# A change to a kernel

A Trainium2 kernel in raw Bass. Each change is traced through the code before it is run; then its result is given, and at the end why.

## The inputs

From the reference program:

~~~python
D_MODEL = 2048
BATCH = 1
SEQ = 256
DEPTH = 1
DEC_BATCH = 8
DEC_SEQ = 1
PAST_LEN = 2048
PAGE_SIZE = 128
CONV_WIDTH = D_MODEL // 2
RET_WIDTH = D_MODEL - CONV_WIDTH
RET_HEADS = 8
RET_HEAD_DIM = RET_WIDTH // RET_HEADS
CONV_K = 3
RET_CHUNK = 128
ROPE_BASE = 10000.0
IN_WIDTH = 3 * CONV_WIDTH + 4 * RET_WIDTH
PEER_HEADS = 8
PEER_NKEYS = 128
PEER_N = PEER_NKEYS * PEER_NKEYS
PEER_QDIM = 256
PEER_HALF = PEER_QDIM // 2
PEER_TOPK = 16
PEER_TOKEN_BLOCK = 128
EPS = 1e-6
GN_EPS = 1e-5
kernel_name = "hymba_conv_retention_peer_step"
_drawn_inputs = setup_inputs
def setup_inputs(seed: int = 0) -> dict:
    key = jax.random.key(seed)
    ks = jax.random.split(key, 16)
    f32 = jnp.float32
    nrm = lambda k, s, sc: jax.random.normal(k, s, f32) * sc
    return {
        'x_prompt': nrm(ks[0], (BATCH, SEQ, D_MODEL), 1.0),
        'x_sample': nrm(ks[1], (DEC_BATCH, DEC_SEQ, D_MODEL), 1.0),
        'state_conv': nrm(ks[2], (DEPTH, DEC_BATCH, CONV_K - 1, CONV_WIDTH), 1.0),
        'state_ret': nrm(ks[3], (DEPTH, DEC_BATCH, RET_HEADS, RET_HEAD_DIM, RET_HEAD_DIM), 1.0),
        'norm_mix_g': 1.0 + nrm(ks[4], (DEPTH, D_MODEL), 0.02),
        'w_in': nrm(ks[5], (DEPTH, D_MODEL, IN_WIDTH), D_MODEL ** -0.5),
        'conv_w': nrm(ks[6], (DEPTH, CONV_K, CONV_WIDTH), CONV_K ** -0.5),
        'ret_gn_g': 1.0 + nrm(ks[7], (DEPTH, RET_WIDTH), 0.02),
        'ret_gn_b': nrm(ks[8], (DEPTH, RET_WIDTH), 0.02),
        'w_out': nrm(ks[9], (DEPTH, D_MODEL, D_MODEL), D_MODEL ** -0.5),
        'norm_ffn_g': 1.0 + nrm(ks[10], (DEPTH, D_MODEL), 0.02),
        'peer_w_q': nrm(ks[11], (DEPTH, D_MODEL, PEER_HEADS * PEER_QDIM), D_MODEL ** -0.5),
        'peer_sub_keys': nrm(ks[12], (DEPTH, PEER_HEADS, 2, PEER_NKEYS, PEER_HALF), PEER_HALF ** -0.5),
        'peer_u': nrm(ks[13], (DEPTH, PEER_N, D_MODEL), D_MODEL ** -0.5),
        'peer_v': nrm(ks[14], (DEPTH, PEER_N, D_MODEL), PEER_HEADS ** -0.5),
        'norm_final_g': 1.0 + nrm(ks[15], (D_MODEL,), 0.02),
    }
def setup_inputs(seed=0):
    import zlib
    import numpy as np
    out = dict(_drawn_inputs(seed))
    spreads = {}
    factors = {'ret_gn_g': 11.877, 'ret_gn_b': 12.096, 'norm_final_g': 20.664, 'norm_ffn_g': 12.939}
    for name, (base, spread) in spreads.items():
        noise = np.random.default_rng([zlib.crc32(name.encode()), seed]).standard_normal(out[name].shape)
        drawn = base * np.exp(spread * noise) if base else spread * noise
        out[name] = __import__('jax').numpy.asarray(drawn.astype(out[name].dtype))
    for name, factor in factors.items():
        out[name] = (out[name] * factor).astype(out[name].dtype)
    return out
~~~

## The kernel

This version passes the check below. Parts that the changes do not touch are left out, as marked.

~~~python
from contextlib import ExitStack, contextmanager
import numpy as np
import concourse.bass as bass
from concourse import mybir
F32 = mybir.dt.float32
F32R = mybir.dt.float32r
U32 = mybir.dt.uint32
BF16 = mybir.dt.bfloat16
ALU = mybir.AluOpType
ACT = mybir.ActivationFunctionType
AX = mybir.AxisListType
P = 128
D = 2048
NPROMPT, NSAMPLE = 256, 8
T = NPROMPT + NSAMPLE
CH = D // P
HEADS = 8
HD = 128
PAST = 2048
NK, TOPK = 128, 16
SETS = 2 * HEADS
PICKS = HEADS * TOPK
EPS, GN_EPS = 1e-6, 1e-5
HALF = 8
HCOLS = HALF * P
RING = 4
BANKS = 4
SQ_RING = 4
GROUP = 8
GROUPS = NK // GROUP
SPAN = 64
GB = 8
BATCHES = T // GB
STAGED = 3
BLOCKS = BATCHES // STAGED
# ... lines 36 to 41 left out
T_HEADS, T_CONV, T_OUT, T_Q = 4 * HEADS, 3 * HEADS, CH, SETS
W_CONV = T_HEADS
W_OUT = W_CONV + T_CONV
# ... lines 45 to 54 left out
FREED_U0 = (T_HEADS + T_CONV) // BANKS
# ... lines 56 to 83 left out
TOK = ((0, 128), (128, 128), (256, 8))
# ... lines 85 to 87 left out
CONSTS = {}
# ... lines 89 to 98 left out
def shape_constants():
# ... lines 100 to 107 left out
    half = HD // 2
# ... lines 109 to 129 left out
class Chain:
    def __init__(self, eng, sem):
        self.eng, self.sem, self.base, self.k = eng, sem, 0, 0
    def did(self, ins):
        ins.then_inc(self.sem, 1)
        self.k += 1
    def wait(self):
        self.eng.wait_ge(self.sem, self.base + self.k)
    @contextmanager
    def fori(self, lo, hi, per):
        base, k = self.base, self.k
        with self.eng.Fori(lo, hi) as i:
# ... lines 142 to 145 left out
def build(nc, halves, xT, conv_state, ret_state, norm_mix, conv_w, gn_g, gn_b, norm_ffn, keysT, norm_fin,
          consts, out_yT, out_conv, out_pret, out_sret):
    with ExitStack() as ctx:
        def sb(name, shape, dt=F32, scope=ctx):
            return scope.enter_context(nc.sbuf_tensor(name, shape, dt))
        def sem(name):
            return ctx.enter_context(nc.semaphore(name))
        raw = sb("raw", [P, RING, HALF, P])
        whi = sb("whi", [P, RING, HALF, P], F32R)
        wlo = sb("wlo", [P, RING, HALF, P], F32R)
        xhi = sb("xhi", [P, CH, T], F32R)
        xlo = sb("xlo", [P, CH, T], F32R)
        acc = sb("acc", [P, CH, T])
        keep = sb("keep", [P, KEEP])
        gains = sb("gains", [P, 3, CH])
        stats = sb("stats", [P, 3, T])
        meansq, rstd, newton = stats[:, 0], stats[:, 1], stats[:, 2]
        total = newton
        i1T = sb("i1T", [P, T, 2], BF16)
        i2T = sb("i2T", [P, T, 2], BF16)
        gate_parts = stats[:].rearrange("p a t -> p (a t)").bitcast(BF16)\
            .rearrange("p (n t d) -> p n t d", n=PARTS, d=2)
# ... lines 168 to 176 stand in the diff
        qT = sb("qT", [P, T], F32, mix)
        swapped = sb("swapped", [P, T], F32, mix)
        rot = sb("rot", [P, T], F32, mix)
        v_tok = sb("v_tok", [P, 2, P], F32, mix)
        k_tok = sb("k_tok", [P, 2, P], F32, mix)
        vs_tok = sb("vs_tok", [NSAMPLE, P], F32, mix)
        ks_tok = sb("ks_tok", [NSAMPLE, P], F32, mix)
        v_diag = sb("v_diag", [NSAMPLE, NSAMPLE, P], F32, mix)
        scored = sb("scored", [P, 2, P], F32, mix)
        qx = sb("qx", [P, P], F32, mix)
        state1 = sb("state1", [P, P], F32, mix)
        state2 = sb("state2", [P, P], F32, mix)
        s_old = sb("s_old", [P, NSAMPLE, P], F32, mix)
        s_new = sb("s_new", [P, NSAMPLE, P], F32, mix)
        oT = sb("oT", [P, T], F32, mix)
        dev = sb("dev", [P, T], F32, mix)
        gnorm = sb("gnorm", [P, T], F32, mix)
        silu = sb("silu", [P, T], F32, mix)
        gn = sb("gn", [P, 2, HEADS], F32, mix)
        cw = sb("cw", [P, HEADS, 3], F32, mix)
        hcs = sb("hcs", [P, T], F32, mix)
        up = sb("up", [P, 2 + NPROMPT], F32, mix)
        us = sb("us", [P, 3, NSAMPLE], F32, mix)
        sconv = sb("sconv", [P, HEADS, 2, NSAMPLE], F32, mix)
        conv_out = sb("conv_out", [P, HEADS, 2 + 2 * NSAMPLE], F32, mix)
        yv = sb("yv", [P, T], F32, mix)
# ... lines 203 to 233 left out
        sc = carve(2, 2, NK)
# ... lines 235 to 275 left out
        bank = [ctx.enter_context(nc.psum_tensor(f"bank{b}", [P, 512], F32)) for b in range(8)]
        ones, ident, iota = (keep[:, CONSTS[n][0]:sum(CONSTS[n])] for n in ("ones", "ident", "iota"))
# ... lines 278 to 281 left out
        hi_done = sem("hi_done")
        lo_done = sem("lo_done")
        half_used = sem("half_used")
        bank_free = [sem(f"bank_free{b}") for b in range(BANKS)]
        keep_in = sem("keep_in")
        consts_in = sem("consts_in")
# ... lines 288 to 293 stand in the diff
        sq_ready = sem("sq_ready")
        sq_used = sem("sq_used")
        sq_summed = sem("sq_summed")
        sum_done = sem("sum_done")
        ms_ready = sem("ms_ready")
        root_ready = sem("root_ready")
        norm_ready = sem("norm_ready")
# ... lines 301 to 316 left out
        y_ready = sem("y_ready")
        x1_ready = sem("x1_ready")
        q_ready = sem("q_ready")
        sc_done = sem("sc_done")
        sc_ready = sem("sc_ready")
# ... lines 322 to 356 left out
        def wait_gates(eng, half):
            for i in range(2):
                eng.wait_ge(gates_stored[i], 16 * stored_of((half + 1) * BLOCKS, i))
# ... lines 360 to 365 left out
        def v_tile(g):
            last = isinstance(g, int) and g == GROUPS - 1
            return W_MAIN + g * TILES_ROUND + (0 if last else GROUP)
        @block.sync
        def _(sp):
            def x_block(c):
                sp.dma_start(acc[:, 4 * c:4 * c + 4, :], xT[:, 4 * c:4 * c + 4, :]).then_inc(x_in[c], 16)
            def first_half(s):
                sp.dma_start(raw[:, s], halves[s]).then_inc(raw_full[s], 16)
            sp.dma_start(gains[:, 0, :], norm_mix).then_inc(gain_in, 16)
# ... lines 376 to 406 left out
            for b in range(CH // 2):
                sp.wait_ge(y_out, b + 1)
                sp.dma_start(out_yT[:, 2 * b:2 * b + 2, :], acc[:, 2 * b:2 * b + 2, :]).then_inc(stored, 16)
# ... lines 410 to 413 left out
        def _(pool):
            pool.wait_ge(x_in[3], 16)
            pool.dma_start(tables[:], consts[:, KEEP:NCONST]).then_inc(consts_in, 16)
            for i, g in ((1, norm_ffn), (2, norm_fin)):
                pool.dma_start(gains[:, i, :], g).then_inc(consts_in, 16)
# ... lines 419 to 434 left out
            pool.wait_ge(y_ready, 2 * HEADS)
# ... lines 436 to 441 left out
            pool.wait_ge(sc_ready, SETS)
            for h in range(HEADS):
                pool.dma_start(packed[h * NSAMPLE:(h + 1) * NSAMPLE], samp[0:NSAMPLE, h]).then_inc(packed_in, 16)
            pool.wait_ge(packed_done, 1)
            for h in range(HEADS):
                rows = slice(h * NSAMPLE, (h + 1) * NSAMPLE)
                pool.dma_start(picks[0:NSAMPLE, :, 2, h], pkpicks[rows]).then_inc(unpacked_in, 16)
            def store_gates(b):
                half, i = b // BLOCKS, stage_of(b)
# ... lines 451 to 462 left out
        def _(act):
            def hi_half(r, off):
                s = off % RING
                act.wait_ge(raw_full[s], 16 * (r + off // RING + 1))
                if not (isinstance(r, int) and RING * r + off < RING):
                    act.wait_ge(half_used, RING * r + off - (RING - 1))
                nc.scalar.copy(whi[:, s], raw[:, s]).then_inc(hi_done, 1)
            def ahead(r, k):
                hi_half(r, 2 * k + 2)
                hi_half(r, 2 * k + 3)
            def tile_done(r, k):
                act.wait_ge(half_used, RING * r + 2 * k + 2)
            def squares_of(c, n, src):
                if not (isinstance(n, int) and n < CH + 2):
                    act.wait_ge(sq_used, n - 1)
                nc.scalar.activation(pair[:, c % 2], src, ACT.Square).then_inc(sq_ready, 1)
            def root(n):
                act.wait_ge(ms_ready, n)
                nc.scalar.activation(rstd, meansq, ACT.Abs_reciprocal_sqrt).then_inc(root_ready, 1)
            def load_root(n):
                nc.scalar.activation(warm[:, n + 1:n + 2], warm[:, 0:1], ACT.Abs_reciprocal_sqrt)
# ... lines 484 to 497 stand in the diff
                    hi_half(0, 1)
            def first_squares():
                hi_half(0, 2)
                hi_half(0, 3)
                for c in range(CH):
                    if c >= SQ_RING:
                        act.wait_ge(sq_used, c - SQ_RING + 1)
                    nc.scalar.activation(squares[:, c % SQ_RING], acc[:, c, :], ACT.Square).then_inc(sq_ready, 1)
                    if c == HALF - 1:
# ... lines 507 to 509 left out
                root(1)
                ahead(0, 3)
            def head(h):
                r, first = h * 2, isinstance(h, int) and h == 0
                tiles, att, norm = steps_of(h)
                if first:
                    first_squares()
                elif tiles:
                    ahead(r, 0)
                if att:
                    act.wait_ge(turned, h)
                    nc.scalar.copy(v_tok[:], bank[4][:, 0:2 * P].rearrange("p (c e) -> p c e", c=2))
                    nc.scalar.copy(vs_tok[:], bank[4][0:NSAMPLE, 2 * P:3 * P]).then_inc(tok_ready, 1)
# ... lines 523 to 526 left out
                if att:
                    act.wait_ge(st_done, h)
                    nc.scalar.copy(state1[:], bank[7][:, 0:P]).then_inc(s1_ready, 1)
                if tiles:
# ... lines 531 to 534 left out
                    if not first:
                        ahead(r, 2)
                if att:
                    act.wait_ge(o_done, h)
                    nc.scalar.copy(oT[:], bank[6][:, 0:T]).then_inc(o_ready, 1)
                    act.wait_ge(bank_free[3], h)
                    nc.scalar.activation(silu[:], silu[:], ACT.Silu).then_inc(silu_done, 1)
                if tiles:
                    tile_done(r, 2)
                    act.wait_ge(rot_ready, h * 2 + 1)
                    swap(2)
                    if not first:
                        ahead(r, 3)
# ... lines 548 to 552 left out
            with act.Fori(2, HEADS) as h:
                head(h)
            for h in range(HEADS, HEADS + 2):
                head(h)
            load_root(1)
            r0 = W_CONV // 2
            with act.Fori(0, HEADS // 4) as i:
                for j in range(4):
                    for n in range(3):
# ... lines 562 to 581 stand in the diff
                for k in range(4):
                    ahead(r0 + i * 2, k)
                    tile_done(r0 + i * 2, k)
                    first = isinstance(i, int) and i == 0
                    if not (first and k < 2):
                        act.wait_ge(sc_done, i * 4 + k - 1)
# ... lines 588 to 593 stand in the diff
            scores_out(SETS - 1, (SETS - 1) % 2)
            def gelu_out(r, k, g):
                tile_done(r, k)
                b = k % BANKS
                nc.scalar.activation(hid[:, slot_of(g, k)], bank[b][:, 0:T].unsqueeze(1), ACT.Gelu)\
                    .then_inc(bank_free[b], 1)
            def stage_out(n):
                act.wait_ge(gb_used, n + 1)
                b, t0 = n // STAGED, n % STAGED * GB
                i = stage_of(b)
                if t0 == 0 and stored_of(b, i):
                    act.wait_ge(gates_stored[i], 16 * stored_of(b, i))
                nc.scalar.copy(stages[i][:, :, t0:t0 + GB], bank[4 + n % 2][:].rearrange("p (t a) -> p a t", t=GB))\
# ... lines 607 to 610 left out
            for n in range(LEAD_TILES):
                r, k = C_LEAD // 2, n
                ahead(r, k)
                if n == EXP_AT:
                    act.wait_ge(gate_shift, 1)
                    nc.scalar.activation(pexp[:, 0:2], pshift[:, 0:2], ACT.Exp)
                    nc.scalar.activation(pexp[0:NSAMPLE, 2], pshift[0:NSAMPLE, 2], ACT.Exp).then_inc(gate_exp, 1)
# ... lines 618 to 624 left out
            def weigh_hi(g, j, freed, buf):
                for k in (2 * j, 2 * j + 1):
# ... lines 627 to 629 left out
                    nc.scalar.copy(expanded(buf)[0][:, k:k + 1], hid[:, slot_of(g, k)]).then_inc(wh_ready, 1)
# ... lines 631 to 657 left out
            for c in range(CH):
                if c % 2 == 0 and c // 2 < GROUP - 1:
                    ahead(r, c // 2)
                act.wait_ge(bank_free[c % BANKS],
# ... lines 662 to 667 left out
        def _(pe):
            def half(r, off, out, mh, ml, start, stop, waits=()):
                s = off % RING
                pe.wait_ge(lo_done, RING * r + off + 1)
                for c in range(HALF):
                    for sem_, need in (waits[c] if c in waits else ()):
                        pe.wait_ge(sem_, need)
                    nc.tensor.matmul(out, whi[:, s, c], mh[c], start=start and c == 0, stop=False)
                    nc.tensor.matmul(out, whi[:, s, c], ml[c], start=False, stop=False)
                    mm = nc.tensor.matmul(out, wlo[:, s, c], mh[c], start=False, stop=stop and c == HALF - 1)
                mm.then_inc(half_used, 1)
            def out_free(o4, off):
                if o4 is None or isinstance(o4, int) and BANKS * o4 + off < BANKS:
                    return
                pe.wait_ge(bank_free[off % BANKS], o4 + off // BANKS)
            def tile(r, k, o4, off, hi_, lo_, waits=({}, {}), between=None):
                out_free(o4, off)
                b = bank[off % BANKS][:, 0:T]
                half(r, 2 * k, b, [hi_[:, c, :] for c in range(HALF)], [lo_[:, c, :] for c in range(HALF)],
                     True, False, waits[0])
                if between:
                    between()
                half(r, 2 * k + 1, b, [hi_[:, HALF + c, :] for c in range(HALF)],
                     [lo_[:, HALF + c, :] for c in range(HALF)], False, True, waits[1])
            def sum_over_partitions(n):
                if n == 1:
                    pe.wait_ge(keep_in, 16)
                    pe.wait_ge(sq_used, CH)
                else:
                    pe.wait_ge(sq_used, n * CH)
                nc.tensor.matmul(bank[7][:, 0:T], ones, total, start=True, stop=True).then_inc(sum_done, 1)
            def norm_waits(base):
                return tuple({c: [(norm_ready, base + (s * HALF + c) // 2 + 1)] for c in range(0, HALF, 2)}
                             for s in range(2))
            def turn(p):
# ... lines 703 to 710 left out
                for t in range(2):
                    mm = nc.tensor.matmul(bank[6][:, t * P:(t + 1) * P], kT[:, t * P:(t + 1) * P],
                                          qT[:, t * P:(t + 1) * P], start=True, stop=True)
                mm.then_inc(turned, 1)
            def states(p):
# ... lines 716 to 721 left out
                for t in range(2):
                    mm = nc.tensor.matmul(bank[4 + t][:], ks_tok[:], v_diag[:, 4 * t:4 * t + 4, :],
                                          start=True, stop=True)
                mm.then_inc(st_done, 1)
            def outputs(p):
# ... lines 727 to 731 left out
                for b in range(NSAMPLE):
                    mm = nc.tensor.matmul(bank[6][:, NPROMPT + b:NPROMPT + b + 1], s_new[:, b],
                                          qT[:, NPROMPT + b:NPROMPT + b + 1], start=True, stop=True)
                mm.then_inc(o_done, 1)
# ... lines 736 to 739 left out
                pe.wait_ge(dsq_ready, p + 1)
                nc.tensor.matmul(bank[7][:, 0:T], ones, gnorm[:], start=True, stop=True).then_inc(var_done, 1)
            def head(h):
                r, first = h * 2, isinstance(h, int) and h == 0
                tiles, att, _ = steps_of(h)
                for k, part in enumerate((turn, states, outputs, mean)):
# ... lines 746 to 752 stand in the diff
            for h in range(2):
                head(h)
            with pe.Fori(2, HEADS) as h:
                head(h)
# ... lines 757 to 763 stand in the diff
                    w = ({}, {})
                    if first and k == 0:
# ... lines 766 to 776 stand in the diff
                    pe.wait_ge(sc_ready, j - 1)
                for t, (t0, n) in enumerate(TOK):
                    mm = nc.tensor.matmul(bank[4 + b][0:n, t * NK:(t + 1) * NK], qs[:, b, t0:t0 + n],
                                          keys_sb[:, j, :], start=True, stop=True)
                mm.then_inc(sc_done, 1)
            def query_tiles(i):
                first = isinstance(i, int) and i == 0
                for k in range(4):
                    w = norm_waits(CH // 2) if first and k == 0 else ({}, {})
                    if first:
                        pe.wait_ge(x1_ready, CH - BANKS + k + 1)
                    else:
# ... lines 789 to 802 stand in the diff
            score(SETS - 1, (SETS - 1) % 2)
            def batch(n, e):
                pe.wait_ge(gb_ready, n + 1)
                if not (isinstance(n, int) and n < 2):
                    pe.wait_ge(gb_out, n - 1)
                for t in range(GB):
                    o = bank[4 + e][:, t * SPAN:(t + 1) * SPAN]
                    for part in range(PARTS):
                        mm = nc.tensor.matmul(o, onehot2[:, e, t], gated1[:, e, part, t],
                                              start=part == 0, stop=part == PARTS - 1)
                mm.then_inc(gb_used, 1)
            for k in range(GROUP):
                if k < BANKS:
# ... lines 816 to 823 stand in the diff
                tile(C_LEAD // 2 + g * (GROUP // 2), k, FREED_U0 + g * (GROUP // BANKS), k, xhi, xlo)
            with pe.Fori(1, TURN_AT // GROUP) as g:
                for k in range(GROUP):
                    lead_tile(g, k)
            for n in range(TURN_AT // GROUP * GROUP, TURN_AT):
                lead_tile(n // GROUP, n % GROUP)
            pe.wait_ge(picks_ready, 1)
            for b, src in ((4, pick1), (5, pick2), (6, pgate)):
                for t, (t0, n) in enumerate(TOK):
                    flat = src[:, t].rearrange("p h k -> p (h k)")
                    mm = nc.tensor.transpose(bank[b][:, t0:t0 + n], flat[0:n], ident[0:n, 0:n])
            mm.then_inc(picks_turned, 1)
# ... lines 836 to 839 left out
            def v_tiles(r, k0, o4, off0, g, buf, hook):
                w_hi, w_lo = expanded(buf)
                for k in range(GROUP):
                    for s in range(2):
# ... lines 844 to 846 left out
                        half(r, 2 * (k0 + k) + s, bank[off % BANKS][:, 0:T], [w_hi[:, c] for c in range(GROUP)],
# ... lines 848 to 866 left out
            sum_over_partitions(3)
        @block.vector
        def _(dve):
# ... lines 870 to 872 left out
            def lo_half(r, off):
                s = off % RING
                dve.wait_ge(hi_done, RING * r + off + 1)
                v.tensor_tensor(wlo[:, s], raw[:, s], whi[:, s].bitcast(F32), ALU.subtract).then_inc(lo_done, 1)
            def ahead(r, k):
                lo_half(r, 2 * k + 2)
                lo_half(r, 2 * k + 3)
            def tile_done(r, k):
                dve.wait_ge(half_used, RING * r + 2 * k + 2)
            def mean_square(scale, eps, src, need):
                for s_, n_ in need:
                    dve.wait_ge(s_, n_)
                v.tensor_scalar(meansq, src, scale, eps, ALU.mult, ALU.add).then_inc(ms_ready, 1)
            def reciprocal_root(n, out=rstd):
                dve.wait_ge(root_ready, n)
                ch.did(v.tensor_tensor(newton, rstd, rstd, ALU.mult))
                ch.wait()
                ch.did(v.tensor_tensor(newton, newton, meansq, ALU.mult))
                ch.wait()
                ch.did(v.tensor_scalar(newton, newton, -0.5, 1.5, ALU.mult, ALU.add))
# ... lines 893 to 918 stand in the diff
                    lo_half(0, 1)
            def add_square(c, n, of):
                dve.wait_ge(sq_ready, n + 1)
                if c == 0:
                    v.tensor_copy(total, of).then_inc(sq_used, 1)
                else:
                    dve.wait_ge(sq_used, n)
                    v.tensor_tensor(total, total, of, ALU.add).then_inc(sq_used, 1)
            def first_norm():
                for c in range(CH):
                    add_square(c, c, squares[:, c % SQ_RING])
                    if c == HALF - 1:
# ... lines 931 to 933 left out
                mean_square(1.0 / D, EPS, bank[7][:, 0:T], [(sum_done, 1)])
                lo_half(0, 7)
                reciprocal_root(1, rx[:])
# ... lines 937 to 939 left out
                ch.did(v.tensor_tensor(four, four, rx[:].unsqueeze(1).to_broadcast([P, 4, T]), ALU.mult))
                ch.wait()
            def rotate(dst, b, cos, sin, n):
                dve.wait_ge(swap_ready, n + 1)
                if not (isinstance(n, int) and n == 0):
                    dve.wait_ge(rot_ready, n)
                v.tensor_tensor(dst[:], bank[b][:, 0:T], table(cos), ALU.mult).then_inc(bank_free[b], 1)
                ch.did(v.tensor_tensor(rot[:], swapped[:], table(sin), ALU.mult))
                ch.wait()
                v.tensor_tensor(dst[:], dst[:], rot[:], ALU.add).then_inc(rot_ready, 1)
            def of_head(name, p, n=1):
                return table(name)[:, bass.ds(p * n, n)]
            def attention_in(p):
# ... lines 953 to 960 left out
                v.tensor_tensor(v_diag[:], vs_tok[:].unsqueeze(1).to_broadcast([NSAMPLE, NSAMPLE, P]),
                                table("diag")[0:NSAMPLE].unsqueeze(2).to_broadcast([NSAMPLE, NSAMPLE, P]),
                                ALU.mult).then_inc(att_ready, 1)
            def new_states(p):
# ... lines 965 to 971 left out
                for t in range(2):
                    last = v.scalar_tensor_tensor(
# ... lines 974 to 976 left out
                last.then_inc(snew_ready, 1)
            def deviation(p):
                dve.wait_ge(o_ready, p + 1)
                dve.wait_ge(mean_done, p + 1)
                v.scalar_tensor_tensor(out=dev[:], in0=bank[7][:, 0:T], scalar=-1.0 / HD, in1=oT[:],
                                       op0=ALU.mult, op1=ALU.add).then_inc(dev_ready, 1)
            def normed(p):
                reciprocal_root(p + 2)
                if not (isinstance(p, int) and p == 0):
                    dve.wait_ge(y_ready, p)
                ch.did(v.tensor_tensor(yv[:], dev[:], rstd, ALU.mult))
                ch.wait()
                ch.did(v.tensor_scalar(yv[:], yv[:], gn[:, 0, bass.ds(p, 1)], gn[:, 1, bass.ds(p, 1)],
                                       ALU.mult, ALU.add))
                ch.wait()
# ... lines 992 to 994 left out
            def values_out(r):
                tile_done(r, 0)
                v.tensor_tensor(vT[:], bank[0][:, 0:T], rx[:], ALU.mult).then_inc(bank_free[0], 1)
            def gates_out(p):
                dve.wait_ge(half_used, RING * (p * 2) + 2 * BANKS)
                v.tensor_tensor(silu[:], bank[3][:, 0:T], rx[:], ALU.mult).then_inc(bank_free[3], 1)
            def head(h):
                r, first = h * 2, isinstance(h, int) and h == 0
# ... lines 1003 to 1012 left out
                if tiles and not first:
                    values_out(r)
                    ahead(r, 1)
# ... lines 1016 to 1021 left out
                if tiles:
                    if not first:
                        ahead(r, 2)
                    tile_done(r, 1)
                    rotate(kT, 1, "cosk", "sink", h * 2)
                    if not first:
                        ahead(r, 3)
                if att:
                    dve.wait_ge(o_done, h)
                if tiles:
                    tile_done(r, 2)
                    rotate(qT, 2, "cosq", "sinq", h * 2 + 1)
                    if first:
                        ahead(r, 3)
                        ch.did(v.tensor_tensor(rx2[:], rx[:], rx[:], ALU.mult))
                if att:
# ... lines 1038 to 1047 stand in the diff
                head(h)
            for h in range(HEADS, HEADS + 2):
                head(h)
            ch.did(v.memset(up[:, 0:2], 0.0))
            with ch.fori(0, HEADS // 4, 4 * 8) as i:
                r, o4 = W_CONV // 2 + i * 6, W_CONV // BANKS + i * 3
                for j in range(4):
                    c = i * 4 + j
                    sel = bass.ds(c, 1)
                    ahead(r, 3 * j)
                    dve.wait_ge(y_ready, HEADS + c)
                    ch.did(v.tensor_copy(us[:, 0:2, :], sconv[:, sel].rearrange("p c a b -> p (c a) b")))
                    ahead(r, 3 * j + 1)
                    bh, bc, bb = ((3 * j + n) % BANKS for n in range(3))
                    tile_done(r, 3 * j)
                    v.tensor_tensor(hcs[:], bank[bh][:, 0:T], rx2[:], ALU.mult).then_inc(bank_free[bh], 1)
                    tile_done(r, 3 * j + 1)
                    dve.wait_ge(bank_free[bh], o4 + (3 * j) // BANKS + 1)
                    ch.did(v.tensor_tensor(us[:, 2, :], bank[bc][:, NPROMPT:T], hcs[:, NPROMPT:T], ALU.mult))
                    v.tensor_tensor(up[:, 2:], bank[bc][:, 0:NPROMPT], hcs[:, 0:NPROMPT], ALU.mult)\
                        .then_inc(bank_free[bc], 1)
                    dve.wait_ge(bank_free[bc], o4 + (3 * j + 1) // BANKS + 1)
                    ch.wait()
# ... lines 1071 to 1074 left out
                    v.tensor_scalar(yv[:, 0:NPROMPT], up[:, 0:NPROMPT], taps[0], None, ALU.mult)
                    ch.did(v.tensor_scalar(yv[:, NPROMPT:], us[:, 0, :], taps[0], None, ALU.mult))
                    for n in range(1, 3):
                        ch.wait()
                        v.scalar_tensor_tensor(out=yv[:, 0:NPROMPT], in0=up[:, n:n + NPROMPT], scalar=taps[n],
                                               in1=yv[:, 0:NPROMPT], op0=ALU.mult, op1=ALU.add)
                        ch.did(v.scalar_tensor_tensor(out=yv[:, NPROMPT:], in0=us[:, n, :], scalar=taps[n],
                                                      in1=yv[:, NPROMPT:], op0=ALU.mult, op1=ALU.add))
                    ahead(r, 3 * j + 2)
                    tile_done(r, 3 * j + 2)
                    ch.wait()
                    v.tensor_tensor(yv[:], yv[:], bank[bb][:, 0:T], ALU.mult).then_inc(bank_free[bb], 1)
# ... lines 1087 to 1110 stand in the diff
            paced = [2 * C_LEAD + 2]
            def pace():
                n = paced[0]
                if n < 2 * (C_LEAD + BATCH_AT - 1) + 2:
                    lo_half(n // RING, n % RING)
                    paced[0] = n + 1
            def no_step():
                pass
            def top16(vals, idx, src, tmp, step=no_step):
                every = range(len(src))
                for t in every:
                    last = v.max(vals[t][:, 0:8], src[t])
                ch.did(last)
                hold()
                for t in every:
                    v.max_index(idx[t][:, 0:8], vals[t][:, 0:8], src[t])
                    last = v.match_replace(tmp[t], vals[t][:, 0:8], src[t], -3.0e38)
                ch.did(last)
                step()
                hold()
                for t in every:
                    last = v.max(vals[t][:, 8:16], tmp[t])
                ch.did(last)
                hold()
                for t in every:
                    last = v.max_index(idx[t][:, 8:16], vals[t][:, 8:16], tmp[t])
                return last
            def top_set(j, b, k, step=no_step):
                dve.wait_ge(sc_ready, j + 1)
                if not (isinstance(j, int) and j == 0):
                    dve.wait_ge(top_done, j)
                ch.wait()
                v.memset(idle, 0.0)
                top16([best4[:, t, k] for t in range(2)], [idx4[:, t, k] for t in range(2)],
                      [sc[:, b, t] for t in range(2)], [sc2[:, t] for t in range(2)], step).then_inc(top_done, 1)
            def keep_sets(i):
                dve.wait_ge(top_done, i * 4 + 4)
                heads = bass.ds(i * 2, 2)
                for t in range(2):
                    b4 = best4[:, t].rearrange("p (h c) k -> p h c k", c=2)
                    i4 = idx4[:, t].rearrange("p (h c) k -> p h c k", c=2)
                    v.tensor_copy(sval[:, t, heads], b4)
                    last = v.tensor_copy(sidx[:, t, heads], i4)
                ch.did(last)
            def query_tiles(i):
# ... lines 1156 to 1168 stand in the diff
            ch.wait()
            pace()
            def sums(out, lists, middle):
                first, second = lists
                at = 0
                for a0, na, nb in RECTS:
# ... lines 1175 to 1179 left out
                    last = v.tensor_tensor(o, first[place + (slice(a0, a0 + na),)].unsqueeze(k + 1).to_broadcast(shape),
                                           second[place + (slice(0, nb),)].unsqueeze(k).to_broadcast(shape), ALU.add)
                    at += na * nb
                return last
            def compare(n, m, with_, op):
                shape = [n, m * TOPK, TOPK // 2, 2]
                return v.tensor_tensor(marks[0:n, 0:m * TOPK * TOPK].rearrange("p (q a d) -> p q a d", a=TOPK // 2, d=2),
                                       twin[0:n, 0:m * TOPK].unsqueeze(2).to_broadcast(shape),
                                       with_[0:n].rearrange("p (a d) -> p a d", d=2).unsqueeze(1).to_broadcast(shape),
                                       op)
            def marked_sum(out, n, m, values, step):
                def view(x):
                    return x[0:n, 0:m * TOPK * TOPK].rearrange("p (m k a) -> p m k a", k=TOPK, a=TOPK)
                ch.did(v.tensor_tensor(view(marked), view(marks), values.to_broadcast([n, m, TOPK, TOPK]), ALU.mult))
                step()
                ch.wait()
                ch.did(v.tensor_reduce(out, view(marked), AX.X, ALU.add))
                ch.wait()
            def decode(n, m, places, ids1, ids2, out1, out2, step=no_step):
# ... lines 1199 to 1206 left out
                ch.wait()
                ch.did(compare(n, m, rows16[:, 0], ALU.is_ge))
                ch.wait()
# ... lines 1210 to 1213 left out
                ch.wait()
                ch.did(compare(n, m, iota16[:, 0:TOPK], ALU.is_equal))
                ch.wait()
# ... lines 1217 to 1220 left out
            for t in range(2):
                last = sums(cand[:, t], (sval[:, t, :, 0], sval[:, t, :, 1]), [P, HEADS])
            ch.did(last)
            def route(h):
                sel = slice(h, h + 1)
                ch.wait()
# ... lines 1227 to 1230 left out
                ch.wait()
# ... lines 1232 to 1239 left out
            last = top16([pkval[0:n, c] for c in range(2)], [pkidx[0:n, c] for c in range(2)],
                         [packed[0:n, c] for c in range(2)], [packed2[0:n, c] for c in range(2)], pace)
            ch.did(last)
            ch.wait()
# ... lines 1244 to 1249 left out
            ch.wait()
            ch.did(v.tensor_copy(pkplaces[0:n, 0], pkpos[0:n]))
            ch.wait()
# ... lines 1253 to 1259 left out
            ch.wait()
            dve.wait_ge(unpacked_in, 16 * HEADS)
            for n, t in ROWS:
                nt = t.stop - t.start
                last = v.tensor_tensor(pshift[0:n, t], pickv[0:n, t],
                                       pickv[0:n, t, :, 0:1].to_broadcast([n, nt, HEADS, TOPK]), ALU.subtract)
            last.then_inc(gate_shift, 1)
# ... lines 1267 to 1277 left out
            for n, t in ROWS:
                last = v.tensor_reduce(ptotal[0:n, t], pexp[0:n, t], AX.X, ALU.add)
            ch.did(last)
            ch.wait()
            for n, t in ROWS:
                last = v.reciprocal(precip[0:n, t], ptotal[0:n, t])
            ch.did(last)
            ch.wait()
            for n, t in ROWS:
                nt = t.stop - t.start
                last = v.tensor_tensor(pgate[0:n, t], pexp[0:n, t],
                                       precip[0:n, t].unsqueeze(3).to_broadcast([n, nt, HEADS, TOPK]), ALU.mult)
            last.then_inc(picks_ready, 1)
# ... lines 1291 to 1298 left out
            ch.wait()
            ch.did(v.tensor_tensor(gate_rest[:, 0], bank[6][:, 0:T], gate_parts[:, 0, :, 0], ALU.subtract))
            ch.wait()
            ch.did(v.tensor_copy(gate_parts[:, 1], twice(gate_rest[:, 0])))
            ch.wait()
            ch.did(v.tensor_tensor(gate_parts[:, 2], twice(gate_rest[:, 0]), gate_parts[:, 1], ALU.subtract))
            ch.wait()
            def batch_in(n):
                half, b, e = n // BATCHES, n % BATCHES, n % 2
# ... lines 1308 to 1318 left out
                ch.wait()
                shape = [P, GB, SPAN // 2, 2]
                for part in range(PARTS):
                    last = v.tensor_tensor(gated1[:, e, part].rearrange("p t (a d) -> p t a d", d=2),
# ... lines 1323 to 1325 left out
                last.then_inc(gb_ready, 1)
# ... lines 1327 to 1335 left out
            def weigh(g, j, buf):
                if j < QUAD:
                    for k in (2 * j, 2 * j + 1):
# ... lines 1339 to 1344 left out
                        v.tensor_tensor(one, one, here[:, k // QUAD, :, k % QUAD], ALU.mult).then_inc(gt_ready, 1)
                if 0 < j <= QUAD:
                    hi, lo = expanded(buf)
                    for k in (2 * j - 2, 2 * j - 1):
                        dve.wait_ge(wh_ready, g * GROUP + k + 1)
                        v.tensor_tensor(lo[:, k:k + 1], hid[:, slot_of(g, k)], hi[:, k:k + 1].bitcast(F32),
                                        ALU.subtract).then_inc(w_ready, 1)
            def add_out(r, k, off, j):
                dve.wait_ge(half_used, RING * r + 2 * k + j % 2 + 1)
                v.tensor_tensor(acc[:, j, :], bank[off % BANKS][:, 0:T], acc[:, j, :], ALU.add)\
                    .then_inc(bank_free[off % BANKS], 1)
# ... lines 1356 to 1403 left out
            for b in range(CH // 2):
                two = acc[:, 2 * b:2 * b + 2, :]
                v.tensor_tensor(two, two, rstd.unsqueeze(1).to_broadcast([P, 2, T]), ALU.mult).then_inc(y_out, 1)
# ... lines 1407 to 1465 left out
~~~

## The check

Each version is built for the chip and then run in the instruction-level simulator with its race detector on. The run must end, and the outputs must be finite and agree with the reference within bounds. A version can fail by a data race, a semaphore race, a deadlock, NaN or inf, wrong values, a read of memory that it has not written, or a refusal by the build. The simulator fills memory that was never written with NaN and refuses most reads of bytes that still belong to an earlier tile.

## Change 1, to the kernel above

~~~diff
--- before.py
+++ after.py
@@ -168,9 +168,10 @@
         iota16 = sb("iota16", [P, NK], BF16)
         pair = sb("pair", [P, 2, T])
         warm = sb("warm", [P, 4])
+        r_tok = sb("r_tok", [P, 3])
         mix = ExitStack()
-        yhi = sb("yhi", [P, 2 * HEADS, T], F32R, mix)
-        ylo = sb("ylo", [P, 2 * HEADS, T], F32R, mix)
+        xghi = sb("xghi", [P, CH, T], F32R, mix)
+        xglo = sb("xglo", [P, CH, T], F32R, mix)
         tables = sb("tables", [P, NCONST - KEEP], F32, mix)
         vT = sb("vT", [P, T], F32, mix)
         kT = sb("kT", [P, T], F32, mix)
@@ -288,6 +289,10 @@
         gain_in = sem("gain_in")
         warm_set = sem("warm_set")
         xh_ready = sem("xh_ready")
+        x2_ready = sem("x2_ready")
+        x2h_ready = sem("x2h_ready")
+        r_turned = sem("r_turned")
+        r_tok_ready = sem("r_tok_ready")
         silu_done = sem("silu_done")
         x_in = [sem(f"x_in{c}") for c in range(4)]
         keys_in = sem("keys_in")
@@ -484,14 +489,16 @@
             def swap(k):
                 nc.scalar.copy(swapped[0:64], bank[k][64:128, 0:T])
                 nc.scalar.copy(swapped[64:128], bank[k][0:64, 0:T]).then_inc(swap_ready, 1)
+            def times_gains(i, c):
+                nc.scalar.activation(xghi[:, c, :], acc[:, c, :], ACT.Identity, scale=gains[:, i, c:c + 1])\
+                    .then_inc(xh_ready, 1)
             act.wait_ge(warm_set, 1)
             load_root(0)
             act.wait_ge(gain_in, 16)
             for c in range(CH):
                 if c % 4 == 0:
                     act.wait_ge(x_in[c // 4], 16)
-                nc.scalar.activation(xhi[:, c, :], acc[:, c, :], ACT.Identity, scale=gains[:, 0, c:c + 1])\
-                    .then_inc(xh_ready, 1)
+                times_gains(0, c)
                 if c == 3:
                     hi_half(0, 0)
                 if c == 11:
@@ -562,20 +569,25 @@
                         k = 3 * j + n
                         ahead(r0 + i * 6, k)
             r0 = W_OUT // 2
-            with act.Fori(0, CH // 4) as i:
-                for k in range(4):
-                    ahead(r0 + i * 2, k)
-                    act.wait_ge(x1_ready, i * 4 + k + 1)
-                    squares_of(k, CH + i * 4 + k, acc[:, i * 4 + k, :])
+            for c in range(CH):
+                ahead(r0, c)
+                act.wait_ge(x1_ready, c + 1)
+                squares_of(c, CH + c, acc[:, c, :])
+                times_gains(1, c)
             root(HEADS + 2)
             samp_sets = samp.rearrange("p h c k -> p (h c) k")
             def scores_out(j, b):
                 act.wait_ge(sc_done, j + 1)
                 if not isinstance(j, int) or j >= 2:
                     act.wait_ge(top_done, j - 1)
-                nc.scalar.copy(sc[:, b, 0:2], bank[4 + b][:, 0:2 * NK].rearrange("p (t k) -> p t k", t=2))
-                nc.scalar.copy(samp_sets[0:NSAMPLE, bass.ds(j, 1)],
-                               bank[4 + b][0:NSAMPLE, 2 * NK:3 * NK].unsqueeze(1)).then_inc(sc_ready, 1)
+                if isinstance(j, int) and j == 0:
+                    act.wait_ge(r_tok_ready, 1)
+                for t in range(2):
+                    nc.scalar.activation(sc[:, b, t], bank[4 + b][:, t * NK:(t + 1) * NK], ACT.Identity,
+                                         scale=r_tok[:, t:t + 1])
+                nc.scalar.activation(samp_sets[0:NSAMPLE, bass.ds(j, 1)],
+                                     bank[4 + b][0:NSAMPLE, 2 * NK:3 * NK].unsqueeze(1), ACT.Identity,
+                                     scale=r_tok[0:NSAMPLE, 2:3]).then_inc(sc_ready, 1)
             r0 = W_Q // 2
             act.wait_ge(keys_in, 32)
             def query_tiles(i):
@@ -588,6 +600,8 @@
                     nc.scalar.copy(qs[:, k % 2], bank[k][:, 0:T]).then_inc(q_ready, 1)
                     if not (first and k == 0):
                         scores_out(i * 4 + k - 1, (k - 1) % 2)
+                    act.wait_ge(x2_ready, i * 4 + k + 1)
+                    nc.scalar.copy(xhi[:, bass.ds(i * 4 + k, 1), :], pair[:, k % 2].unsqueeze(1)).then_inc(x2h_ready, 1)
             query_tiles(0)
             with act.Fori(1, SETS // 4) as i:
                 query_tiles(i)
@@ -746,7 +760,7 @@
                     if att:
                         part(h - 1)
                     if tiles:
-                        tile(r, k, h, k, xhi, xlo, norm_waits(0) if first and k == 0 else ({}, {}),
+                        tile(r, k, h, k, xghi, xglo, norm_waits(0) if first and k == 0 else ({}, {}),
                              (lambda: sum_over_partitions(1)) if first and k == 2 else None)
                 if att:
                     variance(h - 1)
@@ -757,7 +771,7 @@
             head(HEADS)
             with pe.Fori(0, HEADS // 4) as i:
                 for k in range(12):
-                    tile(W_CONV // 2 + i * 6, k, W_CONV // BANKS + i * 3, k, xhi, xlo)
+                    tile(W_CONV // 2 + i * 6, k, W_CONV // BANKS + i * 3, k, xghi, xglo)
             def out_tiles(i):
                 first = isinstance(i, int) and i == 0
                 for k in range(4):
@@ -766,11 +780,10 @@
                         w = tuple({c: [(y_ready, s * HALF + c + 1)] for c in range(HALF)} for s in range(2))
                     if not first:
                         pe.wait_ge(x1_ready, i * 4 + k - 3)
-                    tile(W_OUT // 2 + i * 2, k, FREED_U0 if first else None, k, yhi, ylo, w)
+                    tile(W_OUT // 2 + i * 2, k, FREED_U0 if first else None, k, xhi, xlo, w)
             out_tiles(0)
             with pe.Fori(1, CH // 4) as i:
                 out_tiles(i)
-            sum_over_partitions(2)
             def score(j, b):
                 pe.wait_ge(q_ready, j + 1)
                 if not isinstance(j, int) or j >= 2:
@@ -789,14 +802,21 @@
                         pe.wait_ge(q_ready, i * 4 + k - 3)
                     b = bank[k][:, 0:T]
                     r = W_Q // 2 + i * 2
-                    half(r, 2 * k, b, [xhi[:, c, :] for c in range(HALF)], [xlo[:, c, :] for c in range(HALF)],
+                    half(r, 2 * k, b, [xghi[:, c, :] for c in range(HALF)], [xglo[:, c, :] for c in range(HALF)],
                          True, False, w[0])
-                    if not (first and k == 0):
+                    if first and k == 0:
+                        sum_over_partitions(2)
+                    else:
                         if first and k == 1:
+                            pe.wait_ge(x2_ready, 1)
+                            for t, (t0, n) in enumerate(TOK):
+                                mm = nc.tensor.matmul(bank[7][0:n, t:t + 1], rstd[:, t0:t0 + n], ident[:, 0:1],
+                                                      start=True, stop=True)
+                            mm.then_inc(r_turned, 1)
                             pe.wait_ge(keys_in, 32)
                         score(i * 4 + k - 1, (k - 1) % 2)
-                    half(r, 2 * k + 1, b, [xhi[:, HALF + c, :] for c in range(HALF)],
-                         [xlo[:, HALF + c, :] for c in range(HALF)], False, True, w[1])
+                    half(r, 2 * k + 1, b, [xghi[:, HALF + c, :] for c in range(HALF)],
+                         [xglo[:, HALF + c, :] for c in range(HALF)], False, True, w[1])
             query_tiles(0)
             with pe.Fori(1, SETS // 4) as i:
                 query_tiles(i)
@@ -816,8 +836,9 @@
                     pe.wait_ge(q_ready, SETS - BANKS + k + 1)
                     b = bank[k][:, 0:T]
                     for s in range(2):
+                        w = {c: [(norm_ready, CH + s * HALF + c + 1)] for c in range(HALF)} if k == 0 else {}
                         half(C_LEAD // 2, 2 * k + s, b, [xhi[:, s * HALF + c, :] for c in range(HALF)],
-                             [xlo[:, s * HALF + c, :] for c in range(HALF)], s == 0, s == 1)
+                             [xlo[:, s * HALF + c, :] for c in range(HALF)], s == 0, s == 1, w)
                 else:
                     tile(C_LEAD // 2, k, FREED_U0, k, xhi, xlo)
             def lead_tile(g, k):
@@ -893,26 +914,14 @@
                 ch.wait()
                 ch.did(v.tensor_tensor(out, rstd, newton, ALU.mult))
                 ch.wait()
-            def normalise(i):
-                for b in range(CH // 2):
-                    if i or b:
-                        dve.wait_ge(norm_ready, i * (CH // 2) + b)
-                    for c in range(2):
-                        last = v.scalar_tensor_tensor(out=pair[:, c], in0=acc[:, 2 * b + c, :],
-                                                      scalar=gains[:, i, 2 * b + c:2 * b + c + 1],
-                                                      in1=rstd, op0=ALU.mult, op1=ALU.mult)
-                    ch.did(last)
-                    ch.wait()
-                    ch.did(v.tensor_copy(xhi[:, 2 * b:2 * b + 2, :], pair[:]))
-                    ch.wait()
-                    v.tensor_tensor(xlo[:, 2 * b:2 * b + 2, :], pair[:], xhi[:, 2 * b:2 * b + 2, :].bitcast(F32),
-                                    ALU.subtract).then_inc(norm_ready, 1)
-            for c in range(CH):
-                dve.wait_ge(xh_ready, c + 1)
-                ins = v.scalar_tensor_tensor(out=xlo[:, c, :], in0=acc[:, c, :], scalar=gains[:, 0, c:c + 1],
-                                             in1=xhi[:, c, :].bitcast(F32), op0=ALU.mult, op1=ALU.subtract)
+            def times_gains_low(i, c):
+                dve.wait_ge(xh_ready, i * CH + c + 1)
+                ins = v.scalar_tensor_tensor(out=xglo[:, c, :], in0=acc[:, c, :], scalar=gains[:, i, c:c + 1],
+                                             in1=xghi[:, c, :].bitcast(F32), op0=ALU.mult, op1=ALU.subtract)
                 if c % 2:
                     ins.then_inc(norm_ready, 1)
+            for c in range(CH):
+                times_gains_low(0, c)
                 if c == 3:
                     lo_half(0, 0)
                 if c == 11:
@@ -1038,10 +1047,10 @@
                     deviation(h - 1)
             def split_y(c):
                 ch.wait()
-                ch.did(v.tensor_copy(yhi[:, bass.ds(c, 1), :], yv[:].unsqueeze(1)))
-                ch.wait()
-                v.tensor_tensor(ylo[:, bass.ds(c, 1), :], yv[:].unsqueeze(1),
-                                yhi[:, bass.ds(c, 1), :].bitcast(F32), ALU.subtract).then_inc(y_ready, 1)
+                ch.did(v.tensor_copy(xhi[:, bass.ds(c, 1), :], yv[:].unsqueeze(1)))
+                ch.wait()
+                v.tensor_tensor(xlo[:, bass.ds(c, 1), :], yv[:].unsqueeze(1),
+                                xhi[:, bass.ds(c, 1), :].bitcast(F32), ALU.subtract).then_inc(y_ready, 1)
             for h in range(2):
                 head(h)
             with ch.fori(2, HEADS, 10) as h:
@@ -1087,24 +1096,27 @@
                     dve.wait_ge(bank_free[bb], o4 + (3 * j + 2) // BANKS + 1)
                     ch.did(v.tensor_tensor(yv[:], yv[:], rx[:], ALU.mult))
                     split_y(HEADS + c)
-            def out_tiles(i):
-                for k in range(4):
-                    r = W_OUT // 2 + i * 2
-                    ahead(r, k)
-                    tile_done(r, k)
-                    c = acc[:, bass.ds(i * 4 + k, 1), :]
-                    v.tensor_tensor(c, bank[k][:, 0:T].unsqueeze(1), c, ALU.add).then_inc(x1_ready, 1)
-                    if not isinstance(i, int):
-                        add_square(k + 3, CH + i * 4 + k - 1, pair[:, (k + 3) % 2])
-                    elif k:
-                        add_square(k - 1, CH + k - 1, pair[:, (k - 1) % 2])
-            out_tiles(0)
-            with dve.Fori(1, CH // 4) as i:
-                out_tiles(i)
+            for c in range(CH):
+                ahead(W_OUT // 2, c)
+                tile_done(W_OUT // 2, c)
+                v.tensor_tensor(acc[:, c, :], bank[c % BANKS][:, 0:T], acc[:, c, :], ALU.add).then_inc(x1_ready, 1)
+                if c:
+                    add_square(c - 1, CH + c - 1, pair[:, (c - 1) % 2])
+                    times_gains_low(1, c - 1)
             add_square(CH - 1, 2 * CH - 1, pair[:, 1])
-            mean_square(1.0 / D, EPS, bank[7][:, 0:T], [(sum_done, 2)])
-            reciprocal_root(HEADS + 2)
-            normalise(1)
+            times_gains_low(1, CH - 1)
+            def x2_product(n, e):
+                if not (isinstance(n, int) and n < 2):
+                    dve.wait_ge(norm_ready, CH + n - 1)
+                c = bass.ds(n, 1)
+                v.scalar_tensor_tensor(out=pair[:, e:e + 1], in0=acc[:, c, :],
+                                       scalar=gains[:, 1, c], in1=rstd.unsqueeze(1),
+                                       op0=ALU.mult, op1=ALU.mult).then_inc(x2_ready, 1)
+            def x2_low(n, e):
+                dve.wait_ge(x2h_ready, n + 1)
+                c = bass.ds(n, 1)
+                v.tensor_tensor(xlo[:, c, :], pair[:, e:e + 1], xhi[:, c, :].bitcast(F32), ALU.subtract)\
+                    .then_inc(norm_ready, 1)
             def hold():
                 ch.wait()
                 v.memset(idle, 0.0)
@@ -1156,13 +1168,23 @@
                 for k in range(4):
                     ahead(W_Q // 2 + i * 2, k)
                     if isinstance(i, int) and k == 0:
+                        mean_square(1.0 / D, EPS, bank[7][:, 0:T], [(sum_done, 2)])
+                        reciprocal_root(HEADS + 2)
+                        x2_product(0, 0)
                         continue
+                    x2_product(i * 4 + k, k % 2)
+                    x2_low(i * 4 + k - 1, (k - 1) % 2)
+                    if isinstance(i, int) and k == 1:
+                        dve.wait_ge(r_turned, 1)
+                        v.tensor_copy(r_tok[:, 0:2], bank[7][:, 0:2])
+                        v.tensor_copy(r_tok[0:NSAMPLE, 2:3], bank[7][0:NSAMPLE, 2:3]).then_inc(r_tok_ready, 1)
                     top_set(i * 4 + k - 1, (k - 1) % 2, (k - 1) % 4)
                     if k == 0:
                         keep_sets(i - 1)
             query_tiles(0)
             with ch.fori(1, SETS // 4, 4 * 3 + 1) as i:
                 query_tiles(i)
+            x2_low(CH - 1, 1)
             pace()
             top_set(SETS - 1, 1, 3, pace)
             keep_sets(SETS // 4 - 1)
~~~

### Trace

1. The diff in order.
- Buffers: `r_tok` [P,3] added (12 bytes per partition). `yhi`/`ylo` in `mix` become `xghi`/`xglo` of the same shape.
- Semaphores: `x2_ready`, `x2h_ready`, `r_turned`, `r_tok_ready` added.
- ACT start: `times_gains` writes `xghi` and increments `xh_ready`.
- ACT out phase: unrolled over 16 `c`, with `times_gains(1, c)` added. `root(HEADS + 2)` stays after the loop.
- ACT scores: copies become Identity activations scaled by `r_tok`, with a wait on `r_tok_ready`.
- ACT query: a wait on `x2_ready` and a copy of `pair` into `xhi` follow each tile.
- PE: head and conv tiles read `xghi`/`xglo`, out tiles read `xhi`/`xlo`. `sum_over_partitions(2)` moves inside the first query tile. Three matmuls into bank 7 give `r_turned`. The lead tile at k 0 gains `norm_ready` waits.
- DVE: `normalise` is removed and `times_gains_low` added; `split_y` writes `xhi`/`xlo`; the out phase is unrolled.
- DVE query: `mean_square` and `reciprocal_root` move inside `query_tiles(0)`; `x2_product`, `x2_low` and the `r_tok` copies are added.

2. Storage. `2 * HEADS` equals `CH` = 16, so `xghi`/`xglo` take as many bytes as `yhi`/`ylo`, and the one tensor added is `r_tok`, of 12 bytes. They now stay live through the query tiles, where `yhi`/`ylo` had died. Whether `sc` or other later scratch overlays those bytes depends on left-out lines (203 to 233), so nothing is concluded from it.

3. `norm_ready` counts. `times_gains_low(0, c)` increments on odd `c`: 8. `times_gains_low(1, c)` adds 8: 16. `x2_low` then adds one each up to 32. PE `norm_waits(CH // 2)` asks for 9 to 16. `x2_product(n)` for n ≥ 2 asks for 16+n-1, which is `x2_low(n-2)`; at n = 15 that is 30, given by `x2_low(13)`. The lead tile asks for 17 to 32. The numbers agree.

4. Can `times_gains(1, c)` overwrite `xghi` while conv tiles still read it? It follows `act.wait_ge(x1_ready, c + 1)`. That increment follows DVE's `tile_done(W_OUT // 2, c)`, a `half_used` count from an out tile issued after all conv tiles. The Trainium skill's TensorE page says matmuls complete in program order, so those reads are over. `xglo` is ordered behind the same chain through `xh_ready` 16+c+1.

5. Out phase by hand. ACT at c: `ahead`, wait x1 c+1, square (waits `sq_used` 16+c-1 for c ≥ 2), then `times_gains`. DVE at c: `ahead`, `tile_done`, add, `add_square(c-1)`, low part c-1.
- c = 0: ACT supplies hi halves 2 and 3, DVE splits them and adds, and x1 becomes 1.
- c = 7: ACT's square needs `sq_used` 22, given by `add_square(5)` in DVE's trip 6. DVE needs `sq_ready` 23, ACT's square of 6.
- c = 15: ACT supplies halves 32 and 33, and DVE splits them. `add_square(15)` brings `sq_used` to 32.
This phase advances and ends.

6. Weight half positions at the end of that phase. `W_OUT` = 32 + 24 = 56, so its halves start at index 4·28 = 112. The out phase covers `ahead` offsets 2 to 33, indices 114 to 145, so `hi_done` stands at 146 and so does `lo_done`. Out has 16 tiles, 32 halves, so the query halves begin at index 144. `W_Q` itself is assigned in a left-out line, but that position needs `W_Q // 2` = 36. ACT has therefore converted query offsets 0 and 1 and no more.

7. The next thing on ACT is `root(HEADS + 2)`, whose first line is `act.wait_ge(ms_ready, n)` with n = 10. Which increment is the tenth? `root(1)` takes the first; `reciprocal_root(p + 2)` for eight heads consumes 2 to 9; the matching per-head `mean_square` calls are in left-out lines, but each root is paired with one by this numbering. The tenth is `mean_square(1.0 / D, EPS, bank[7][:, 0:T], [(sum_done, 2)])`, now inside DVE's `query_tiles(0)`.

8. DVE reaches it how? After `times_gains_low(1, CH - 1)` only definitions stand before `query_tiles(0)`, apart from any small work in left-out lines. Its printed body is `for k in range(4):`, then `ahead(W_Q // 2 + i * 2, k)`, and only then `if isinstance(i, int) and k == 0:` with `mean_square`. At i = 0, k = 0, `ahead` runs `lo_half(36, 2)`, which waits `hi_done` ≥ 4·36 + 2 + 1 = 147.

9. Could `hi_done` reach 147 while ACT waits in `root(10)`? Only `hi_half` increments it, and only ACT runs `hi_half`. The half with index 146 is `ahead(r0 + i * 2, k)` at k = 0 of ACT's `query_tiles(0)`. That call stands after `root(HEADS + 2)` and after `act.wait_ge(keys_in, 32)`. The Trainium skill's PSUM page states that the ScalarE and VectorE queues are strict FIFO, so neither side can pass its blocked wait.

10. Does PE break the knot? PE's query half 0 at index 144 needs `lo_done` 145, which is met, and `sum_over_partitions(2)` needs `sq_used` 32, also met; `sum_done` reaches 2. PE's half at 145 can run too. But index 146 needs `lo_done` 147, which DVE has not given. `sum_done` is not what DVE stands on; it stands one call earlier on `hi_done`. The removed code had `mean_square` before `query_tiles(0)`, so `ms_ready` came without needing half 146. The cycle is ACT on `ms_ready` 10, DVE on `hi_done` 147.

11. Remaining places, briefly.
- `x2_ready` 1 follows `reciprocal_root`, so the PE reads of `rstd` would be ordered.
- The bank 7 matmul writes columns 0 to 2 after DVE has consumed the sum.
- `r_tok` is copied after `r_turned`, and `scores_out(0, ...)` waits `r_tok_ready`; ACT's later calls follow in program order.
- `pair` slots: `x2_product(n)` waits for `x2_low(n-2)`, and ACT's copy precedes that through `x2h_ready`.
None of these precedes the stop.

12. The cycle of steps 7 to 9 does not depend on timing: both waits are always issued in that order with those counts, and no third engine supplies either. Possible overlay trouble from step 2 would only arise later, in the query tiles. The forecast is that the kernel stops at the start of the query phase, with ACT and DVE waiting on each other.

Verdict before the run: it deadlocks (chance of passing: 3 in 100).

### Result

The version deadlocked.

~~~text
DeadlockException: Deadlock detected!
simulate(): machine quiescent with 53 timeline(s) still parked — deadlock:
  core 0 I-1507: parked on SemWait { wait: SyncWait { sync_type: semaphore, id: 130, ant_name: Some("ms_ready"), wait_mode: sem_ge_imm, wait_value: Some(10), wait_reg: None }, receive_overhead_ns: 8 }
  core 0 I-22300: parked on SemWait { wait: SyncWait { sync_type: semaphore, id: 104, ant_name: Some("hi_done"), wait_mode: sem_ge_imm, wait_value: Some(147), wait_reg: None }, receive_overhead_ns: 7 }
  core 0 I-25667: parked on SemWait { wait: SyncWait { sync_type: semaphore, id: 105, ant_name: Some("lo_done"), wait_mode: sem_ge_reg, wait_value: None, wait_reg: Some("SP_tmp_87") }, receive_overhead_ns: 0 }
[cut]
~~~

## Trying a fix

Steps 7 to 9 found it. I-1507, parked on `ms_ready` 10, fits ACT's `root(HEADS + 2)`; I-22300, on `hi_done` 147, fits DVE's first query `ahead`. I-25667's register-held `lo_done` count cannot be checked. Moving the mean square and root ahead of that call breaks the cycle.

~~~diff
--- before.py
+++ after.py
@@ -1167,8 +1167,9 @@
             def query_tiles(i):
                 for k in range(4):
-                    ahead(W_Q // 2 + i * 2, k)
                     if isinstance(i, int) and k == 0:
                         mean_square(1.0 / D, EPS, bank[7][:, 0:T], [(sum_done, 2)])
                         reciprocal_root(HEADS + 2)
+                    ahead(W_Q // 2 + i * 2, k)
+                    if isinstance(i, int) and k == 0:
                         x2_product(0, 0)
                         continue
~~~

PE reaches `sum_over_partitions(2)` with `lo_done` 145, `norm_ready` 9 to 12 and `sq_used` 32, all given by the out phase. So `ms_ready` 10 and `root_ready` come without half 146, and ACT then supplies it. No count changes. The later query waits close by hand. The remaining risk is the hidden overlay of query scratch on `xghi` and `xglo`, which now live longer and rest on left-out lines. Chance of passing: 75 in 100.

The patched version passed the check.

The run confirms that this order completes within bounds; the patched version was not run on a chip. The one hunk cures the cycle, because `ms_ready` 10 no longer needs half 146. DVE now splits halves 146 and 147 after the root, which is the order that the code had before change 1. Moving ACT's `root(HEADS + 2)` behind its first query `ahead` would be another place to mend. The forecast's overlay risk was a guess at left-out lines.

## Why change 1 failed

The deciding rule comes from the code: each engine issues its waits in program order, so neither can reach an increment that stands behind its own blocked wait. Before the change, `mean_square` stood ahead of DVE's `query_tiles(0)`, which made ACT's early `root` harmless. A chip would hang too: the Trainium skill's page on debugging hangs lists unsatisfiable semaphore waits as a cause (not run).

The trace in hindsight. The forecast was right, and steps 6 to 9 decided it. Step 7 rested on left-out per-head `mean_square` calls, and step 6 on a left-out `W_Q`; the message bears out both. Step 2's doubt about scratch overlaying `xghi`/`xglo` is settled for the simulator, since the patched version keeps that allocation and passed. The accesses of step 11 also stand in that version and passed there.

To carry over. When a producer on one engine is moved behind a staging call such as `ahead`, check that the other engine's wait for it does not still stand before the call that supplies that staging, and count both semaphores at that point.
